# A change to a kernel

A Trainium2 kernel in raw Bass. Each change is traced through the code before it is run; then its result is given, and at the end why.

## The inputs

From the reference program:

~~~python
D_MODEL = 1024
BATCH = 1
SEQ = 1024
DEPTH = 1
DEC_BATCH = 8
DEC_SEQ = 8
PAST_LEN = 1024
PAGE_SIZE = 128
M_HEADS = 4
M_DQK = 128
M_DV = D_MODEL // M_HEADS
M_CHUNK = 64
A_HEADS = 16
A_KV = 4
A_HD = D_MODEL // A_HEADS
A_GROUP = A_HEADS // A_KV
WINDOW = 128
WIN_CACHE = min(WINDOW, PAST_LEN)
D_FF = 4 * D_MODEL
EPS = 1e-6
F_BIAS = 3.0
_SIZES = (M_HEADS * M_DQK, M_HEADS * M_DQK, M_HEADS * M_DV, M_HEADS * M_DV, M_HEADS, M_HEADS,
          A_HEADS * A_HD, A_KV * A_HD, A_KV * A_HD, D_MODEL, D_MODEL)
D_IN = 2 * M_HEADS * M_DQK + 2 * M_HEADS * M_DV + 2 * M_HEADS + A_HEADS * A_HD + 2 * A_KV * A_HD + 2 * D_MODEL
kernel_name = 'hybrid_mlstm_swa_sink_decoder_step'
_drawn_inputs = setup_inputs
def setup_inputs(seed: int = 0) -> dict:
    key = jax.random.key(seed)
    ks = jax.random.split(key, 20)
    nrm = lambda k, shape, scale: jax.random.normal(k, shape, jnp.float32) * scale
    b_i = nrm(ks[9], (DEPTH, M_HEADS), 0.1)
    b_f = F_BIAS + nrm(ks[10], (DEPTH, M_HEADS), 0.5)
    return {
        'x_prompt': nrm(ks[0], (BATCH, SEQ, D_MODEL), 1.0),
        'x_sample': nrm(ks[1], (DEC_BATCH, DEC_SEQ, D_MODEL), 1.0),
        'state_C': nrm(ks[2], (DEPTH, DEC_BATCH, M_HEADS, M_DQK, M_DV), 0.3),
        'state_n': nrm(ks[3], (DEPTH, DEC_BATCH, M_HEADS, M_DQK), 1.0),
        'state_m': jax.random.uniform(ks[4], (DEPTH, DEC_BATCH, M_HEADS), jnp.float32, -1.0, 1.0),
        'cache_k': nrm(ks[5], (DEPTH, DEC_BATCH, WIN_CACHE, A_KV, A_HD), 1.0),
        'cache_v': nrm(ks[6], (DEPTH, DEC_BATCH, WIN_CACHE, A_KV, A_HD), 1.0),
        'norm_attn': 1.0 + nrm(ks[7], (DEPTH, D_MODEL), 0.02),
        'w_in': nrm(ks[8], (DEPTH, D_MODEL, D_IN), D_MODEL ** -0.5),
        'b_gate': jnp.concatenate([b_i, b_f], axis=-1),
        'mlstm_norm': 1.0 + nrm(ks[11], (DEPTH, M_HEADS * M_DV), 0.02),
        'sinks': nrm(ks[12], (DEPTH, A_HEADS), 0.5),
        'w_out': nrm(ks[13], (DEPTH, D_MODEL, D_MODEL), D_MODEL ** -0.5),
        'norm_mlp': 1.0 + nrm(ks[14], (DEPTH, D_MODEL), 0.02),
        'w_up': nrm(ks[15], (DEPTH, D_MODEL, D_FF), D_MODEL ** -0.5),
        'w_down': nrm(ks[16], (DEPTH, D_FF, D_MODEL), D_FF ** -0.5),
        'norm_final': 1.0 + nrm(ks[17], (D_MODEL,), 0.02),
    }
def setup_inputs(seed=0):
    import zlib
    import numpy as np
    out = dict(_drawn_inputs(seed))
    spreads = {}
    factors = {'mlstm_norm': 21.572, 'sinks': 200.0, 'norm_mlp': 9.047, 'norm_final': 23.528}
    for name, (base, spread) in spreads.items():
        noise = np.random.default_rng([zlib.crc32(name.encode()), seed]).standard_normal(out[name].shape)
        drawn = base * np.exp(spread * noise) if base else spread * noise
        out[name] = __import__('jax').numpy.asarray(drawn.astype(out[name].dtype))
    for name, factor in factors.items():
        out[name] = (out[name] * factor).astype(out[name].dtype)
    return out
~~~

## The kernel

This version passes the check below. Parts that the changes do not touch are left out, as marked.

~~~python
from contextlib import ExitStack
import concourse.bass as bass
from concourse import mybir
F32 = mybir.dt.float32
F32R = mybir.dt.float32r
I32 = mybir.dt.int32
ALU = mybir.AluOpType
ACT = mybir.ActivationFunctionType
P = 128
D = 1024
SEQ = 1024
NSEQ = 8
DSEQ = 8
T = SEQ + NSEQ * DSEQ
NT = (T + P - 1) // P
KT = D // P
# ... lines 17 to 20 left out
HD = 64
NKV = 4
GRP = 4
WIN = 128
FF = 4096
EPS = 1e-6
BIG = 1e30
C_MQ = 0
C_MK = C_MQ + MH * DK
C_MV = C_MK + MH * DK
C_MO = C_MV + MH * DV
C_GATE = C_MO + MH * DV
C_AQ = C_GATE + 2 * MH
C_AK = C_AQ + D
C_AV = C_AK + NKV * HD
C_GA = C_AV + NKV * HD
C_GB = C_GA + D
WCOLS = 256
BLK = KT * (WCOLS + 8)
CHUNKS = [(0, 384), (384, 384), (768, 320)]
QK_SCALE = float(DK) ** -0.5
ATT_SCALE = float(HD) ** -0.5
NG = FF // WCOLS
# ... lines 44 to 53 left out
BLOCKS = block_list()
NPROJ = len(BLOCKS) - 4
NATURAL = ("v", "av", "out")
def n_units(b):
    return NT if BLOCKS[b][0] in NATURAL else 2 * len(CHUNKS)
FIRST_UNIT = [sum(n_units(x) for x in range(b)) for b in range(NPROJ + 1)]
PROJ_UNITS = FIRST_UNIT[NPROJ]
OUT_UNITS = 4 * NT
B_MLP = len(BLOCKS)
RING = 3
SPLIT_AT = 3
# ... lines 65 to 73 stand in the diff
    return [(b, u) for b in range(first, last + 1) for u in range(n_units(b))]
def spread(units, slots):
    n, out, at = sum(slots), [], 0
    for k in range(len(slots)):
        upto = -(-len(units) * sum(slots[:k + 1]) // n)
        out.append(units[at:upto])
        at = upto
# ... lines 81 to 84 left out
SLOTS = [[1, 1, 1] for _ in range(NT)]
SLOTS[SAMPLE_AT] = [1, 1, 1, 1]
SLOTS[NT - 1] = [1, 1]
def ml_fills(units, first):
    parts = spread(units, [first] + [n for x in SLOTS for n in x])
    out, at = [], 1
# ... lines 91 to 94 left out
FILL_ML = [ml_fills(units_of(4, 7), 2), ml_fills(units_of(8, 11), 1)]
# ... lines 96 to 126 left out
def layer_kernel(nc, x_prompt, x_sample, state_C, state_n, state_m, cache_k, cache_v, norm_attn, w_in, b_gate,
# ... lines 128 to 136 left out
    w_up_k = w_up[0].rearrange("(k p) c -> p k c", p=P)
    w_dn_k = w_down[0].rearrange("(k p) c -> p k c", p=P)
# ... lines 139 to 142 left out
    with ctx:
        def scope_alloc(stack):
            def alloc(name, shape, dt=F32):
                return stack.enter_context(nc.sbuf_tensor(name, shape, dt))
            return alloc
        sb = scope_alloc(ctx)
        def sem(name):
            return ctx.enter_context(nc.semaphore(name))
        bank = [ctx.enter_context(nc.psum_tensor(f"bank{n}", [P, 512], F32)) for n in range(8)]
# ... lines 152 to 154 left out
        gain_b = sb("gain_b", [P, D])
        with ExitStack() as s:
            raw = scope_alloc(s)("raw", [P, 2, BLK])
        w_lo = sb("w_lo", [P, 2, BLK], F32R)
        w_hi = sb("w_hi", [P, 2, BLK], F32R)
        xT_hi = sb("xT_hi", [P, KT, T], F32R)
        xT_lo = sb("xT_lo", [P, KT, T], F32R)
        stat = sb("stat", [P, 3, NT])
        rstd = sb("rstd", [P, 3, NT])
        neghalf = sb("neghalf", [P, 2])
# ... lines 165 to 170 stand in the diff
            xin = a("xin", [P, 3, D])
            xn = a("xn", [P, 2, D])
            junk = a("junk", [P, D])
        s = ExitStack()
        with s:
            a = scope_alloc(s)
            hT = a("hT", [P, KT, T])
# ... lines 178 to 192 left out
            with ExitStack() as s2:
                a2 = scope_alloc(s2)
# ... lines 195 to 212 left out
        with ExitStack() as s:
# ... lines 214 to 221 left out
            with ExitStack() as s2:
                a2 = scope_alloc(s2)
# ... lines 224 to 226 left out
            with ExitStack() as s2:
                a2 = scope_alloc(s2)
                kc = a2("kc", [P, 2, NKV * HD])
                vc = a2("vc", [P, 2, NKV * HD])
                kcT = a2("kcT", [P, 2, 2, P])
                sprob = a2("sprob", [P, 2, 192])
                spT = a2("spT", [P, 2, P])
# ... lines 234 to 248 stand in the diff
        w_hi_half = sem("w_hi_half")
        w_lo_done = sem("w_lo_done")
        gain_in = sem("gain_in")
        const_in = sem("const_in")
        consts = sem("consts")
        norm_sq = sem("norm_sq")
        norm_rs = sem("norm_rs")
        norm_xn = sem("norm_xn")
        norm_tp = sem("norm_tp")
        norm_hi = sem("norm_hi")
        norm_lo = sem("norm_lo")
        gemm_a = sem("gemm_a")
        free_a = sem("free_a")
        gemm_v = sem("gemm_v")
        free_v = sem("free_v")
# ... lines 264 to 334 left out
        mg_lo = sem("mg_lo")
        x2_in = [sem(f"x2_in{n}") for n in range(NT)]
        re_done = sem("re_done")
# ... lines 338 to 343 stand in the diff
        y_rdy = sem("y_rdy")
        out_dma = sem("out_dma")
        def w_view(t, b, k):
            n = WCOLS + 8 if b == 0 else WCOLS
# ... lines 348 to 361 left out
        RAW_AT = [16 * sum(RAW_DMAS[b % 2:b + 1:2]) for b in range(B_MLP)]
        RAW_ALL = RAW_AT[-2:]
        def by_group(v):
            return v.rearrange("t (g c) -> t g c", g=GRP)
        def cols(i):
            return slice(i * P, i * P + rows_of(i))
        def done_before(b):
            if b < NPROJ:
                return gemm_a, FIRST_UNIT[b + 1]
            return gemm_v, NT * (b - NPROJ + 1)
        S_PER = NT
        AQ_BLOCKS = (12, 14)
        GB_BLOCKS = (24, 25)
        def out_ring(m):
# ... lines 376 to 385 stand in the diff
            def load_block(b):
                kind = BLOCKS[b][0]
                if b >= 2:
                    sp.wait_ge(*done_before(b - 2))
                r = raw[:, b % 2, 0:KT * WCOLS].rearrange("p (k c) -> p k c", k=KT)
                if b == 0:
                    r = raw[:, b % 2, 0:BLK].rearrange("p (k c) -> p k c", k=KT)
                    sp.dma_start(r[:, :, 0:8], w_in_k[:, :, C_GATE:C_GATE + 8],
                                 allow_slow_non_contiguous=True).then_inc(raw_in[b % 2], 16)
                    sp.dma_start(r[:, :, 8:], w_in_k[:, :, C_MV:C_MV + DV]).then_inc(raw_in[b % 2], 16)
                elif kind in ("v", "mk", "mq", "av", "ak"):
                    c0 = {"v": C_MV, "mk": C_MK, "mq": C_MQ, "av": C_AV, "ak": C_AK}[kind]
                    c0 += WCOLS * (BLOCKS[b][1] if len(BLOCKS[b]) > 1 else 0)
                    sp.dma_start(r, w_in_k[:, :, c0:c0 + WCOLS]).then_inc(raw_in[b % 2], 16)
                elif kind == "out":
                    cq = BLOCKS[b][1]
                    src = w_out[0].rearrange("(p h g c) n -> h p c g n", p=2, h=2, g=GRP)
                    for h in range(2):
                        for p in range(2):
                            sp.dma_start(r[64 * h:64 * h + 64, GRP * p:GRP * p + GRP, :],
                                         src[h, p, :, :, cq * WCOLS:(cq + 1) * WCOLS]).then_inc(raw_in[b % 2], 16)
                else:
                    c0 = {"aq": C_AQ, "mo": C_MO, "ga": C_GA, "gb": C_GB}[kind]
                    _, p, gg = BLOCKS[b]
                    for h in range(2):
                        for g in range(2):
                            at = c0 + (2 * p + h) * 256 + (2 * gg + g) * HD
# ... lines 413 to 523 left out
            def sampled(fills):
# ... lines 525 to 549 left out
                for s in range(NSEQ):
                    at = slice(s * DSEQ, (s + 1) * DSEQ)
                    sp.dma_start(s_k[0, s, WIN - DSEQ:].rearrange("t h d -> t (h d)"),
                                 kout[at, 1, :]).then_inc(out_dma, 16)
                    sp.dma_start(s_v[0, s, WIN - DSEQ:].rearrange("t h d -> t (h d)"),
                                 avn[at, NT - 1, :]).then_inc(out_dma, 16)
# ... lines 556 to 567 left out
            sp.dma_start(gain_b[:, :], norm_mlp[0].partition_broadcast(P)).then_inc(gain_in, 16)
            load_block(NPROJ + 1)
            sp.wait_ge(mg_lo, NT)
            for i in range(NT):
# ... lines 572 to 599 stand in the diff
            sp.wait_ge(pc_out, 64)
            sp.wait_ge(cin_out[0], 2 * 16 * PAIRS)
            sp.wait_ge(cin_out[1], 2 * 16 * PAIRS)
# ... lines 603 to 606 left out
        def _(pe):
            def tr(out, in_, rows):
                return nc.tensor.transpose(out, in_, ident[0:rows, 0:rows])
            def norm_transposes(t, src):
                i = t % NT
                rows = rows_of(i)
                pe.wait_ge(norm_xn, t + 1)
# ... lines 614 to 920 left out
            for cq in range(4):
                b = NPROJ + cq
                pe.wait_ge(w_lo_done, b + 1)
                for i in range(NT):
# ... lines 925 to 927 left out
                    if m >= out_ring(m):
                        pe.wait_ge(free_v, m - out_ring(m) + 1)
                    step = 0
                    for k in range(KT):
                        for w, x in PASSES:
                            last = nc.tensor.matmul(bank[m % out_ring(m)][0:rows_of(i), 0:WCOLS], x[:, k, cols(i)],
                                                    w_view(w, b, k), start=(step == 0), stop=(step == 3 * KT - 1))
                            step += 1
# ... lines 936 to 1000 stand in the diff
            def link(ins):
                chain[0] += 1
                ins.then_inc(act_chain, 1)
                act.wait_ge(act_chain, chain[0])
            def split(b, half=None):
                act.wait_ge(raw_in[b % 2], RAW_AT[b])
                at = part_cols(b, half)
                nc.scalar.activation(w_hi[:, b % 2, at], raw[:, b % 2, at], ACT.Copy)\
                    .then_inc(w_hi_half if half == 0 else w_hi_done, 1)
            def square(t, src, to):
                rows = rows_of(tile_of(t))
                if t:
                    act.wait_ge(norm_sq, t)
                ins = nc.scalar.activation(to[0:rows, :], src, ACT.Square,
                                           accum_out=stat[0:rows, t // NT, t % NT:t % NT + 1])
                ins.then_inc(norm_sq, 1)
# ... lines 1017 to 1025 left out
            def read_unit(b, u):
                kind = BLOCKS[b][0]
                n = FIRST_UNIT[b] + u
                src = bank[BANK_OF[n]]
# ... lines 1030 to 1063 left out
                else:
                    c0, cn = CHUNKS[u % 3]
# ... lines 1066 to 1268 left out
            act.wait_ge(gemm_a, PROJ_UNITS)
            for i in range(NT):
# ... lines 1271 to 1274 left out
                nc.scalar.activation(xT_hi[:, :, cols(i)], hT[:, :, cols(i)], ACT.Copy).then_inc(mg_hi, 1)
# ... lines 1276 to 1278 left out
            def split_mlp(raw_n, slot):
                act.wait_ge(raw_in[slot], raw_n)
                n = KT * WCOLS
                nc.scalar.activation(w_hi[:, slot, 0:n], raw[:, slot, 0:n], ACT.Copy).then_inc(w_hi_done, 1)
            for i in range(NT):
                t = NT + i
                act.wait_ge(free_v, 3 * NT + i + 1)
                square(t, x2[0:rows_of(i), i, :], junk2)
                if i == 2:
                    split_mlp(RAW_ALL[0] + 16, 0)
# ... lines 1289 to 1323 stand in the diff
            chain = [0]
            def link(ins):
                chain[0] += 1
                ins.then_inc(dve_chain, 1)
                dve.wait_ge(dve_chain, chain[0])
            def split(b, half=None):
                if half == 0:
                    dve.wait_ge(w_hi_half, b - 1)
                else:
                    dve.wait_ge(w_hi_done, b + 1)
                at = part_cols(b, half)
                ins = nc.vector.tensor_tensor(w_lo[:, b % 2, at], raw[:, b % 2, at], w_hi[:, b % 2, at].bitcast(F32),
                                              ALU.subtract)
                if half != 0:
                    ins.then_inc(w_lo_done, 1)
            def normalise(t, src, dst, wait_slot):
# ... lines 1340 to 1345 left out
            def norm_tile(t, src, dst):
                def slot():
# ... lines 1348 to 1359 left out
            def gate_scans():
# ... lines 1361 to 1365 left out
                for b in range(NSEQ):
                    at = slice(SEQ + b * DSEQ, SEQ + (b + 1) * DSEQ)
# ... lines 1368 to 1392 left out
            def gate_columns():
                dve.wait_ge(gate_q4, 3)
                for b, i0, k, r in ((4, 0, 4, P), (5, 4, 4, P), (6, 8, 1, 64)):
                    for q in range(4):
                        if q != 1:
                            src = bank[b][0:r, 0:k * P].rearrange("t (i q h) -> t i q h", q=4, h=32)[:, :, q, 0:MH]
# ... lines 1399 to 1644 left out
            for i in range(NT):
# ... lines 1646 to 1648 left out
                nc.vector.tensor_tensor(xT_lo[:, :, cols(i)], hT[:, :, cols(i)], xT_hi[:, :, cols(i)].bitcast(F32),
                                        ALU.subtract).then_inc(mg_lo, 1)
            def split_mlp(count, slot):
# ... lines 1652 to 1658 stand in the diff
                        split(NPROJ + 1 + cq)
                    m = NT * cq + i
# ... lines 1661 to 1665 left out
                    dve.wait_ge(gemm_v, m + 1)
                    v = x2[0:r, i, cq * WCOLS:(cq + 1) * WCOLS]
                    nc.vector.tensor_tensor(v, bank[m % out_ring(m)][0:r, 0:WCOLS], v, ALU.add).then_inc(free_v, 1)
# ... lines 1669 to 1672 left out
                    if i >= 1:
                        norm_tile(NT + i - 1, x2[:, i - 1, :], ybuf)
                    if i == 4:
                        split_mlp(B_MLP + 1, 0)
                    if i >= 2:
                        rest_x(NT + i - 2)
# ... lines 1679 to 1726 stand in the diff
                def slot():
# ... lines 1728 to 1738 stand in the diff
                    final(n - 1)
            final(NT - 1)
        @block.gpsimd
        def _(pool):
            chain = [0]
            def link(ins):
                chain[0] += 1
                ins.then_inc(pool_chain, 1)
                pool.wait_ge(pool_chain, chain[0])
# ... lines 1748 to 1753 left out
            def rms(t):
                rows = rows_of(tile_of(t))
                pool.wait_ge(norm_sq, t + 1)
                v = rstd[0:rows, t // NT, t % NT:t % NT + 1]
                link(nc.gpsimd.tensor_scalar(v, stat[0:rows, t // NT, t % NT:t % NT + 1], 1.0 / D, EPS,
                                             ALU.mult, ALU.add))
                nc.gpsimd.tensor_tensor(v, v, neghalf[0:rows, 0:1], ALU.pow).then_inc(norm_rs, 1)
# ... lines 1761 to 1796 left out
            def ml_keys(s):
# ... lines 1798 to 1802 left out
                for hh in range(2):
                    ins = nc.gpsimd.tensor_tensor(kwz[:, hh, :, :],
# ... lines 1805 to 1841 left out
            for u in range(2 * HALF):
# ... lines 1843 to 1845 left out
                                        pattern=[[0, GRP], [1, P]], channel_multiplier=-1).then_inc(at_p1, 1)
                if at_unit(u)[0]:
# ... lines 1848 to 1854 stand in the diff
_OUTS = [(1, SEQ, D), (NSEQ, DSEQ, D), (1, 1, MH, DK, DV), (1, 1, MH, DK), (1, 1, MH),
         (1, 1, WIN, NKV, HD), (1, 1, WIN, NKV, HD), (1, NSEQ, MH, DK, DV), (1, NSEQ, MH, DK), (1, NSEQ, MH),
         (1, NSEQ, WIN, NKV, HD), (1, NSEQ, WIN, NKV, HD)]
def kernel(**inputs):
# ... lines 1859 to 1864 left out
    for name in _INS:
        a = _np.ascontiguousarray(inputs[name])
        arrays[f"in_{name}"] = a
        args.append(nc.dram_tensor(f"in_{name}", a.shape, _mybir.dt.from_np(a.dtype), kind="ExternalInput").ap())
    for i, shape in enumerate(_OUTS):
        args.append(nc.dram_tensor(f"out_{i}", shape, _mybir.dt.float32, kind="ExternalOutput").ap())
# ... lines 1871 to 1873 left out
~~~

## The check

Each version is built for the chip and then run in the instruction-level simulator with its race detector on. The run must end, and the outputs must be finite and agree with the reference within bounds. A version can fail by a data race, a semaphore race, a deadlock, NaN or inf, wrong values, a read of memory that it has not written, or a refusal by the build. The simulator fills memory that was never written with NaN and refuses most reads of bytes that still belong to an earlier tile. The race detector takes semaphore waits and drains, with what follows from them, as order. Queue order serves between TensorE's matmuls and transposes, except in the row-tile case below; on another engine it does not order a compute instruction's write after an earlier compute instruction's read, whatever the distance. It also counts as data races, when nothing orders them, two engines on one PSUM bank and 32-partition quadrant, reads included; two matmuls from different row tiles of one tiling mode into one bank and quadrant; and two Pool instructions in which different Q7 cores both read or both write the same 16 partitions, the cores being counted from each operand's start partition. A wait on an engine's compute instruction covers its earlier compute instructions. Most reads of SBUF or PSUM bytes last written under another tensor's name are refused, padding included.

## Change 1, to the kernel above

~~~diff
--- before.py
+++ after.py
@@ -65,9 +65,42 @@
 NB = SEQ // P
 MASKW = WIN + (2 * NSEQ - 1) * DSEQ
 UP_UNITS = 2 * len(CHUNKS)
-DN_UNITS = 2 * NT
+LAST_UNITS = 2 * NT
 DN_ORDER = [NT - 1] + list(range(NT - 1))
 NS = NSEQ * DSEQ
+FIRST_ORDER = [(0, 0), (0, 1), (0, 2), (1, 1), (1, 2), (1, 0)]
+UP_ORDER = [(0, 1), (0, 2), (1, 1), (1, 2), (0, 0), (1, 0)]
+HT = SEQ // 2
+HB = HT // P
+HD2 = D // 2
+LAST = NG - 1
+A11, A12, A22, A21, S1, S2, S3, S4 = 0, 1, 2, 3, 3, 4, 5, 6
+B11, B12, B21, B22, T1, T2, T3, T4 = range(8)
+PLACE = ["P1 0", "P5 0", "P5 1", "P1 1", "P5 2", "P5 3", "P1 2", "N 0", "N 1", "P1 3", "P7 0", "P7 1", "P7 2", "P2 0",
+         "P7 3", "P6 0", "P6 1", "P2 1", "P6 2", "P6 3", "P4 0", "P2 2", "P4 1", "P4 2", "P4 3", "P2 3",
+         "P3 0", "P3 1", "P3 2", "P3 3"]
+BY_POOL = [x for x in PLACE if x[:2] in ("P1", "P2")]
+BY_DVE = [x for x in PLACE if x[:2] not in ("P1", "P2")]
+DN_UNITS, DN_READS, DN_COPIES = len(PLACE), len(BY_DVE), len(BY_POOL)
+BANKS = 6
+def up_unit_of(g, u):
+    return (FIRST_ORDER if isinstance(g, int) and g == 0 else UP_ORDER)[u]
+def unit_bank(g, u):
+    return u if isinstance(g, int) and g == 0 and u < 2 else 2 + u
+def hid_parts(g, u):
+    tile, c = up_unit_of(g, u)
+    c0, cn = CHUNKS[c]
+    out = []
+    if tile:
+        if c0 < SEQ:
+            out.append((A12 * HT + c0, c0, min(cn, SEQ - c0)))
+    else:
+        if c0 < HT:
+            out.append((A11 * HT + c0, c0, min(cn, HT - c0)))
+        if isinstance(g, int) and g == LAST and c0 + cn > HT:
+            lo = max(c0, HT)
+            out.append((A21 * HT + lo - HT, lo, min(c0 + cn, SEQ) - lo))
+    return tile, out, max(c0 + cn - SEQ, 0)
 def tile_of(t):
     return t % NT if t < 2 * NT else DN_ORDER[t % NT]
 def units_of(first, last):
@@ -165,6 +198,27 @@
         mnorm = sb("mnorm", [P, KT])
         sink_b = sb("sink_b", [P, 16])
         sink_s = sb("sink_s", [P, 1])
+        with ExitStack() as s:
+            a = scope_alloc(s)
+            x2 = a("x2", [P, NT, D])
+            with ExitStack() as s2:
+                a2 = scope_alloc(s2)
+                ybuf = a2("ybuf", [P, 2, D])
+                junk2 = a2("junk2", [P, D])
+            e5 = a("e5", [P, 4, HD2])
+            e6 = a("e6", [P, 4, HD2])
+            e1 = a("e1", [P, 4, HD2])
+            hf = a("hf", [P, 2, T])
+            a_hi = a("a_hi", [P, 7 * HT], F32R)
+            with ExitStack() as s2:
+                sf = scope_alloc(s2)("sf", [P, 7, HT])
+            a_lo = a("a_lo", [P, 7 * HT], F32R)
+            smp = a("smp", [P, 2, 2 * NS], F32R)
+            t_hi = a("t_hi", [P, 4 * HD2], F32R)
+            with ExitStack() as s2:
+                tf = scope_alloc(s2)("tf", [P, 4 * HD2])
+            t_lo = a("t_lo", [P, 4 * HD2], F32R)
+            relu = a("relu", [P, 2, 384])
         sig = sb("sig", [P, 2, 384])
         with ExitStack() as s:
             a = scope_alloc(s)
@@ -234,15 +288,6 @@
                 o2 = a2("o2", [P, P])
                 qsmp = a2("qsmp", [P, 2, NSEQ, GRP, DSEQ])
                 sst = a2("sst", [P, 2, 6])
-        with ExitStack() as s:
-            a = scope_alloc(s)
-            x2 = a("x2", [P, NT, D])
-            hid_hi = a("hid_hi", [P, 2, 2, T + NS], F32R)
-            hid_lo = a("hid_lo", [P, 2, 2, T], F32R)
-            relu = a("relu", [P, 2, 384])
-            sqr = a("sqr", [P, 2, 384])
-            ybuf = a("ybuf", [P, 2, D])
-            junk2 = a("junk2", [P, D])
         x_in = [sem(f"x_in{n}") for n in range(3)]
         raw_in = [sem(f"raw_in{n}") for n in range(2)]
         w_hi_done = sem("w_hi_done")
@@ -338,6 +383,16 @@
         hi_done = sem("hi_done")
         sq_done = sem("sq_done")
         lo_done = sem("lo_done")
+        up_lo = sem("up_lo")
+        t_f = sem("t_f")
+        t_h = sem("t_h")
+        t_l = sem("t_l")
+        s_f = sem("s_f")
+        s_h = sem("s_h")
+        s_l = sem("s_l")
+        free_c = sem("free_c")
+        c_added = sem("c_added")
+        joined = sem("joined")
         y_out = [sem(f"y_out{n}") for n in range(2)]
         folded = sem("folded")
         folded_in = sem("folded_in")
@@ -376,10 +431,33 @@
             return 8 if m < 3 * NT else 4
         def at_unit(u):
             return u % (2 * NB) // 2, u // (2 * NB), u % 2
+        def a_tile(t, n, q):
+            return t[:, n * HT + q * P:n * HT + (q + 1) * P]
+        def b_part(n, lo):
+            if n >= T1:
+                return (t_lo if lo else t_hi)[:, (n - T1) * HD2:(n - T1 + 1) * HD2]
+            return (w_lo if lo else w_hi)[:, 1, n * HD2:(n + 1) * HD2]
+        def made(g, name):
+            return g * DN_UNITS + (OUT_UNITS + PLACE.index(name) + 1)
+        def read(g, n):
+            return g * DN_READS + (OUT_UNITS + n)
         def score_bank(u, half):
             return bank[2 + 2 * (u % 2) + half]
         def prev_count(u):
             return u + 1 - 2 * (at_unit(u)[1] + 1)
+        def join_first(engine, link, q):
+            two = slice(q, q + 2)
+            hi = x2[:, HB + q:HB + q + 2, HD2:D]
+            link(engine.tensor_tensor(e6[:, two, :], e6[:, two, :], e1[:, two, :], ALU.add))
+            engine.tensor_tensor(x2[:, two, 0:HD2], x2[:, two, 0:HD2], e1[:, two, :], ALU.add)
+            link(engine.tensor_tensor(hi, hi, e6[:, two, :], ALU.add))
+            link(engine.tensor_tensor(e6[:, two, :], e6[:, two, :], e5[:, two, :], ALU.add))
+        def join_second(engine, link, q):
+            two = slice(q, q + 2)
+            lo, hi = x2[:, HB + q:HB + q + 2, 0:HD2], x2[:, HB + q:HB + q + 2, HD2:D]
+            link(engine.tensor_tensor(lo, lo, hi, ALU.add))
+            engine.tensor_tensor(hi, hi, e5[:, two, :], ALU.add)
+            return engine.tensor_tensor(x2[:, two, HD2:D], x2[:, two, HD2:D], e6[:, two, :], ALU.add)
         block = ctx.enter_context(nc.Block())
         @block.sync
         def _(sp):
@@ -572,28 +650,23 @@
                 sp.dma_start(x2[0:rows_of(i), i, :], x_rows(i)).then_inc(x2_in[i], 16)
             load_block(NPROJ + 2)
             load_block(NPROJ + 3)
-            def up_dma(g, slot):
-                sp.dma_start(raw[:, slot, 0:KT * WCOLS].rearrange("p (k c) -> p k c", k=KT),
-                             w_up_k[:, :, bass.ds(g * WCOLS, WCOLS)]).then_inc(raw_in[slot], 16)
+            def up_dma(g):
+                sp.dma_start(raw[:, 0, 0:KT * WCOLS].rearrange("p (k c) -> p k c", k=KT),
+                             w_up_k[:, :, bass.ds(g * WCOLS, WCOLS)]).then_inc(raw_in[0], 16)
             def dn_dma(g):
-                sp.dma_start(raw[:, 0, 0:2 * D].rearrange("p (k c) -> p k c", k=2),
-                             w_dn_k[:, bass.ds(2 * g, 2), :]).then_inc(raw_in[0], 16)
+                sp.dma_start(raw[:, 1, 0:2 * D].rearrange("p (k c) -> p k c", k=2),
+                             w_dn_k[:, bass.ds(2 * g, 2), :]).then_inc(raw_in[1], 16)
             sp.wait_ge(gemm_v, 3 * NT)
-            up_dma(0, 0)
+            up_dma(0)
             sp.wait_ge(gemm_v, OUT_UNITS)
-            up_dma(1, 1)
-            sp.wait_ge(gemm_a, PROJ_UNITS + UP_UNITS)
             dn_dma(0)
-            with sp.Fori(2, NG) as g:
+            with sp.Fori(1, NG) as g:
                 sp.wait_ge(gemm_a, g * UP_UNITS + PROJ_UNITS)
-                up_dma(g, 1)
-                sp.wait_ge(gemm_v, g * DN_UNITS + (OUT_UNITS - DN_UNITS))
-                dn_dma(g - 1)
-            sp.wait_ge(norm_xn, 2 * NT)
+                up_dma(g)
+                sp.wait_ge(gemm_v, g * DN_UNITS + OUT_UNITS)
+                dn_dma(g)
+            sp.wait_ge(c_added, LAST * DN_COPIES)
             sp.dma_start(gain_b[:, :], norm_final.partition_broadcast(P)).then_inc(gain_in, 16)
-            sp.wait_ge(gemm_a, PROJ_UNITS + UP_UNITS * NG)
-            sp.dma_start(raw[:, 1, 0:2 * D].rearrange("p (k c) -> p k c", k=2),
-                         w_dn_k[:, 2 * (NG - 1):2 * NG, :]).then_inc(raw_in[1], 16)
             for n, i in enumerate(DN_ORDER):
                 sp.wait_ge(y_rdy, n + 1)
                 sp.dma_start(y_rows(i), ybuf[0:rows_of(i), n % 2, :]).then_inc(y_out[n % 2], 16)
@@ -936,65 +1009,133 @@
                     last.then_inc(gemm_v, 1)
                     if cq == 3 and i >= 2:
                         norm_transposes(NT + i - 2, ybuf)
-            def up_unit(g, u, slot, hslot):
-                tile, (c0, cn) = u // 3, CHUNKS[u % 3]
-                n = hslot * UP_UNITS + u
-                pe.wait_ge(free_a, g * UP_UNITS + (PROJ_UNITS + u - 3))
+            def up_unit(g, u):
+                tile, c = up_unit_of(g, u)
+                c0, cn = CHUNKS[c]
+                if not isinstance(g, int) or g:
+                    name = PLACE[u - BANKS]
+                    if name in BY_DVE:
+                        pe.wait_ge(free_v, read(g, BY_DVE.index(name) + 1 - DN_READS))
+                    else:
+                        pe.wait_ge(free_c, g * DN_COPIES + (BY_POOL.index(name) + 1 - DN_COPIES))
                 step = 0
                 for k in range(KT):
                     for w, x in PASSES:
                         last = nc.tensor.matmul(
-                            bank[n % 4][:, 0:cn], w[:, slot, k * WCOLS + tile * P:k * WCOLS + (tile + 1) * P],
+                            bank[unit_bank(g, u)][:, 0:cn], w[:, 0, k * WCOLS + tile * P:k * WCOLS + (tile + 1) * P],
                             x[:, k, c0:c0 + cn], start=(step == 0), stop=(step == 3 * KT - 1))
                         step += 1
                 last.then_inc(gemm_a, 1)
-            def up(g, wait_b, slot, hslot):
-                pe.wait_ge(w_lo_done, wait_b)
+            def up(g):
+                pe.wait_ge(up_lo, g + 1)
                 for u in range(UP_UNITS):
-                    up_unit(g, u, slot, hslot)
-            def down(g, wait_b, slot, hslot):
-                pe.wait_ge(w_lo_done, wait_b)
+                    up_unit(g, u)
+            def take_bank(g, name):
+                m = PLACE.index(name)
+                if m < BANKS:
+                    pe.wait_ge(free_a, g * UP_UNITS + (PROJ_UNITS + m + 1))
+                elif PLACE[m - BANKS] in BY_DVE:
+                    pe.wait_ge(free_v, read(g, BY_DVE.index(PLACE[m - BANKS]) + 1))
+                else:
+                    pe.wait_ge(free_c, g * DN_COPIES + (BY_POOL.index(PLACE[m - BANKS]) + 1))
+                return bank[2 + m % BANKS]
+            def product(g, name, a, b):
+                q = int(name[-1])
+                out = take_bank(g, name)
+                nc.tensor.matmul(out[:, :], a_tile(a_hi, a, q), b_part(b, False), start=True, stop=False)
+                nc.tensor.matmul(out[:, :], a_tile(a_lo, a, q), b_part(b, False), start=False, stop=False)
+                nc.tensor.matmul(out[:, :], a_tile(a_hi, a, q), b_part(b, True), start=False,
+                                 stop=True).then_inc(gemm_v, 1)
+            def sampled_rows(out, half):
+                for k in range(2):
+                    for w in (w_hi, w_lo):
+                        last = nc.tensor.matmul(out[:, :], smp[:, k, :],
+                                                w[:, 1, k * D + half * HD2:k * D + (half + 1) * HD2],
+                                                start=(k == 0 and w is w_hi), stop=(k == 1 and w is w_lo))
+                last.then_inc(gemm_v, 1)
+            def down(g):
+                pe.wait_ge(lo_done, g * UP_UNITS + (UP_UNITS - 1))
+                pe.wait_ge(w_lo_done, g + (B_MLP + 1))
+                product(g, "P1 0", A11, B11)
+                pe.wait_ge(t_l, g + 1)
+                pe.wait_ge(s_l, g * 4 + 1)
+                product(g, "P5 0", S1, T1)
+                product(g, "P5 1", S1, T1)
+                product(g, "P1 1", A11, B11)
+                product(g, "P5 2", S1, T1)
+                product(g, "P5 3", S1, T1)
+                product(g, "P1 2", A11, B11)
+                sampled_rows(take_bank(g, "N 0"), 0)
+                sampled_rows(take_bank(g, "N 1"), 1)
+                product(g, "P1 3", A11, B11)
+                pe.wait_ge(s_l, g * 4 + 2)
+                product(g, "P7 0", S3, T3)
+                product(g, "P7 1", S3, T3)
+                product(g, "P7 2", S3, T3)
+                pe.wait_ge(lo_done, g * UP_UNITS + UP_UNITS)
+                product(g, "P2 0", A12, B21)
+                product(g, "P7 3", S3, T3)
+                pe.wait_ge(s_l, g * 4 + 3)
+                product(g, "P6 0", S2, T2)
+                product(g, "P6 1", S2, T2)
+                product(g, "P2 1", A12, B21)
+                product(g, "P6 2", S2, T2)
+                product(g, "P6 3", S2, T2)
+                product(g, "P4 0", A22, T4)
+                product(g, "P2 2", A12, B21)
+                product(g, "P4 1", A22, T4)
+                product(g, "P4 2", A22, T4)
+                product(g, "P4 3", A22, T4)
+                product(g, "P2 3", A12, B21)
+                pe.wait_ge(s_l, g * 4 + 4)
+                product(g, "P3 0", S4, B22)
+                product(g, "P3 1", S4, B22)
+                product(g, "P3 2", S4, B22)
+                product(g, "P3 3", S4, B22)
+            def last_down():
+                g = LAST
+                pe.wait_ge(w_lo_done, g + (B_MLP + 1))
                 pe.wait_ge(lo_done, g * UP_UNITS + UP_UNITS)
                 for n, i in enumerate(DN_ORDER):
-                    if i == NT - 1:
-                        passes, at = ((w_hi, hid_hi), (w_lo, hid_hi)), slice(SEQ, SEQ + P)
-                    else:
-                        passes, at = ((w_hi, hid_hi), (w_hi, hid_lo), (w_lo, hid_hi)), cols(i)
                     for half in range(2):
-                        d = hslot * DN_UNITS + 2 * n + half
-                        pe.wait_ge(free_v, g * DN_UNITS + (OUT_UNITS + 2 * n + half - 3))
+                        d = 2 * n + half
+                        if d < BANKS:
+                            pe.wait_ge(free_a, g * UP_UNITS + PROJ_UNITS + d + 1)
+                        else:
+                            pe.wait_ge(free_v, read(g, d - BANKS + 1))
+                        out = bank[2 + d % BANKS]
+                        if i == NT - 1:
+                            sampled_rows(out, half)
+                            continue
                         step = 0
-                        for k in range(2):
-                            for w, x in passes:
-                                last = nc.tensor.matmul(
-                                    bank[4 + d % 4][:, :], x[:, hslot, k, at],
-                                    w[:, slot, k * D + half * 512:k * D + half * 512 + 512],
-                                    start=(step == 0), stop=(step == 2 * len(passes) - 1))
+                        for a, b in (((A11, A21)[i // HB], B11 + half), ((A12, A22)[i // HB], B21 + half)):
+                            for x, lo in ((a_hi, False), (a_lo, False), (a_hi, True)):
+                                last = nc.tensor.matmul(out[:, :], a_tile(x, a, i % HB), b_part(b, lo),
+                                                        start=(step == 0), stop=(step == 5))
                                 step += 1
                         last.then_inc(gemm_v, 1)
-                    if n == 1 and isinstance(g, int) and g == NG - 1:
-                        pe.wait_ge(free_v, g * DN_UNITS + OUT_UNITS + 2)
+                    if n == 1:
+                        pe.wait_ge(free_v, read(g, 2))
                         for half in range(2):
                             nc.tensor.matmul(bank[half][0:NS, :], ident[:, NS:P],
                                              x2[:, NT - 1, half * 512:half * 512 + 512],
                                              start=True, stop=True).then_inc(folded, 1)
-            pe.wait_ge(w_lo_done, B_MLP + 1)
+            pe.wait_ge(up_lo, 1)
             pe.wait_ge(norm_lo, 2 * (NT + 3))
-            up_unit(0, 0, 0, 0)
+            up_unit(0, 0)
             norm_transposes(2 * NT - 2, ybuf)
             pe.wait_ge(norm_lo, 2 * (NT + 6))
-            up_unit(0, 1, 0, 0)
+            up_unit(0, 1)
             norm_transposes(2 * NT - 1, ybuf)
             pe.wait_ge(norm_lo, 4 * NT)
             for u in range(2, UP_UNITS):
-                up_unit(0, u, 0, 0)
-            with pe.Fori(0, NG // 2 - 1) as it:
-                for x in range(2):
-                    up(it * 2 + (1 + x), it * 4 + (B_MLP + 2 + 2 * x), 1, (1 + x) % 2)
-                    down(it * 2 + x, it * 4 + (B_MLP + 3 + 2 * x), 0, x)
-            up(NG - 1, B_MLP + 2 * NG - 2, 1, 1)
-            down(NG - 2, B_MLP + 2 * NG - 1, 0, 0)
-            down(NG - 1, B_MLP + 2 * NG, 1, 1)
+                up_unit(0, u)
+            down(0)
+            with pe.Fori(1, LAST) as g:
+                up(g)
+                down(g)
+            up(LAST)
+            last_down()
         @block.scalar
         def _(act):
             chain = [0]
@@ -1289,35 +1430,69 @@
                 if i >= 1:
                     round_x(t - 1)
             round_x(2 * NT - 1)
-            def read_up(g, hslot, raw_n, slot):
+            def split_hid(g, u):
+                tile, parts, m = hid_parts(g, u)
+                c0 = CHUNKS[up_unit_of(g, u)[1]][0]
+                for to, at, n in parts:
+                    ins = nc.scalar.activation(a_hi[:, to:to + n], relu[:, u % 2, at - c0:at - c0 + n], ACT.Square)
+                if m:
+                    ins = nc.scalar.activation(smp[:, tile, 0:m], relu[:, u % 2, SEQ - c0:SEQ - c0 + m], ACT.Square)
+                ins.then_inc(hi_done, 1)
+            def round_sum(g, n):
+                act.wait_ge(s_f, g * 4 + (n - S1 + 1))
+                nc.scalar.activation(a_hi[:, n * HT:(n + 1) * HT], sf[:, n, :], ACT.Copy).then_inc(s_h, 1)
+            def read_up(g):
+                sums = not isinstance(g, int) or g < LAST
                 for u in range(UP_UNITS):
-                    tile, (c0, cn) = u // 3, CHUNKS[u % 3]
-                    n = hslot * UP_UNITS + u
+                    cn = CHUNKS[up_unit_of(g, u)[1]][1]
                     act.wait_ge(gemm_a, g * UP_UNITS + (PROJ_UNITS + u + 1))
-                    if u >= 2:
+                    if u >= 2 or not isinstance(g, int) or g:
                         act.wait_ge(lo_done, g * UP_UNITS + (u - 1))
-                    elif not isinstance(g, int) or g:
-                        act.wait_ge(lo_done, g * UP_UNITS + (u - 1))
-                    nc.scalar.activation(relu[:, u % 2, 0:cn], bank[n % 4][:, 0:cn], ACT.Relu).then_inc(free_a, 1)
+                    nc.scalar.activation(relu[:, u % 2, 0:cn], bank[unit_bank(g, u)][:, 0:cn],
+                                         ACT.Relu).then_inc(free_a, 1)
                     act.wait_ge(free_a, g * UP_UNITS + (PROJ_UNITS + u + 1))
-                    nc.scalar.activation(hid_hi[:, hslot, tile, c0:c0 + cn], relu[:, u % 2, 0:cn],
-                                         ACT.Square).then_inc(hi_done, 1)
+                    split_hid(g, u)
                     if u == 1:
-                        split_mlp(raw_n, slot)
-            read_up(0, 0, RAW_ALL[1] + 16, 1)
-            with act.Fori(0, NG // 2 - 1) as it:
-                for x in range(2):
-                    g = it * 2 + (1 + x)
-                    read_up(g, (1 + x) % 2, it * 32 + (RAW_ALL[0] + 32 + 16 * x), 0)
-                    split_mlp(it * 32 + (RAW_ALL[1] + 32 + 16 * x), 1)
-            g = NG - 1
-            read_up(g, 1, RAW_ALL[0] + 16 * NG, 0)
-            split_mlp(RAW_ALL[1] + 16 * NG, 1)
+                        split_mlp(g * 16 + (RAW_ALL[1] + 16), 1)
+                    if u == 2 and sums:
+                        act.wait_ge(t_f, g * 4 + 4)
+                        nc.scalar.activation(t_hi[:, :], tf[:, :], ACT.Copy).then_inc(t_h, 1)
+                    if u == (3 if not isinstance(g, int) or g else 4) and sums:
+                        round_sum(g, S1)
+                    if u == 4 and sums:
+                        round_sum(g, S2)
+                        round_sum(g, S3)
+            def copy_product(g, name):
+                e = BY_POOL.index(name)
+                act.wait_ge(gemm_v, made(g, name))
+                if e >= 2 or not isinstance(g, int) or g:
+                    act.wait_ge(c_added, g * DN_COPIES + (e - 1))
+                at = (e % 2) * HD2
+                nc.scalar.activation(gain_b[:, at:at + HD2], bank[2 + PLACE.index(name) % BANKS][:, :],
+                                     ACT.Copy).then_inc(free_c, 1)
+            def read_down(g):
+                copy_product(g, "P1 0")
+                copy_product(g, "P1 1")
+                round_sum(g, S4)
+                copy_product(g, "P1 2")
+                copy_product(g, "P1 3")
+                split_mlp(g * 16 + (RAW_ALL[0] + 32), 0)
+                copy_product(g, "P2 0")
+                copy_product(g, "P2 1")
+                copy_product(g, "P2 2")
+                copy_product(g, "P2 3")
+            read_up(0)
+            act.wait_ge(norm_xn, 2 * NT)
+            read_down(0)
+            with act.Fori(1, LAST) as g:
+                read_up(g)
+                read_down(g)
+            read_up(LAST)
             for n, i in enumerate(DN_ORDER):
                 if i == NT - 1:
                     act.wait_ge(folded_in, 2)
                 else:
-                    act.wait_ge(free_v, OUT_UNITS + DN_UNITS * g + 2 * n + 2)
+                    act.wait_ge(free_v, read(LAST, 2 * n + 2))
                 square(2 * NT + n, x2[0:rows_of(i), i, :], junk2)
         @block.vector
         def _(dve):
@@ -1652,7 +1827,7 @@
                 dve.wait_ge(w_hi_done, count)
                 n = KT * WCOLS
                 nc.vector.tensor_tensor(w_lo[:, slot, 0:n], raw[:, slot, 0:n], w_hi[:, slot, 0:n].bitcast(F32),
-                                        ALU.subtract).then_inc(w_lo_done, 1)
+                                        ALU.subtract).then_inc(w_lo_done if slot else up_lo, 1)
             for cq in range(4):
                 for i in range(NT):
                     if i == 3 and cq < 3:
@@ -1679,48 +1854,96 @@
             norm_tile(2 * NT - 1, x2[0:rows_of(NT - 1), NT - 1, :], ybuf)
             rest_x(2 * NT - 2)
             rest_x(2 * NT - 1)
-            def hidden(g, hslot, count, slot):
+            def rest_sum(n):
+                at = slice(n * HT, (n + 1) * HT)
+                nc.vector.tensor_tensor(a_lo[:, at], sf[:, n, :], a_hi[:, at].bitcast(F32), ALU.subtract).then_inc(s_l, 1)
+            def hidden(g):
+                sums = not isinstance(g, int) or g < LAST
                 for u in range(UP_UNITS):
-                    tile, (c0, cn) = u // 3, CHUNKS[u % 3]
+                    tile, parts, m = hid_parts(g, u)
+                    c0, cn = CHUNKS[up_unit_of(g, u)[1]]
                     dve.wait_ge(free_a, g * UP_UNITS + (PROJ_UNITS + u + 1))
-                    nc.vector.tensor_tensor(sqr[:, u % 2, 0:cn], relu[:, u % 2, 0:cn], relu[:, u % 2, 0:cn],
+                    if u == 0 and (not isinstance(g, int) or g):
+                        dve.wait_ge(s_f, g * 4)
+                    nc.vector.tensor_tensor(hf[:, tile, c0:c0 + cn], relu[:, u % 2, 0:cn], relu[:, u % 2, 0:cn],
                                             ALU.mult).then_inc(sq_done, 1)
                     dve.wait_ge(sq_done, g * UP_UNITS + (u + 1))
                     dve.wait_ge(hi_done, g * UP_UNITS + (u + 1))
-                    n = min(cn, SEQ - c0)
-                    ins = nc.vector.tensor_tensor(hid_lo[:, hslot, tile, c0:c0 + n], sqr[:, u % 2, 0:n],
-                                                  hid_hi[:, hslot, tile, c0:c0 + n].bitcast(F32), ALU.subtract)
-                    if n < cn:
-                        ins = nc.vector.tensor_tensor(hid_hi[:, hslot, tile, T:T + NS], sqr[:, u % 2, n:cn],
-                                                      hid_hi[:, hslot, tile, SEQ:T].bitcast(F32), ALU.subtract)
+                    for to, at, n in parts:
+                        ins = nc.vector.tensor_tensor(a_lo[:, to:to + n], hf[:, tile, at:at + n],
+                                                      a_hi[:, to:to + n].bitcast(F32), ALU.subtract)
+                    if m:
+                        ins = nc.vector.tensor_tensor(smp[:, tile, NS:NS + m], hf[:, tile, SEQ:SEQ + m],
+                                                      smp[:, tile, 0:m].bitcast(F32), ALU.subtract)
                     ins.then_inc(lo_done, 1)
-                    if u == 1:
-                        split_mlp(count, slot)
-            def accumulate(g, hslot, n):
+                    if u == 2:
+                        if sums:
+                            dve.wait_ge(t_f, g * 4 + 4)
+                        split_mlp(g * 2 + (B_MLP + 2), 1)
+                    if not sums:
+                        if u == 0:
+                            dve.wait_ge(c_added, LAST * DN_COPIES)
+                            join_first(nc.vector, link, 0)
+                        elif u == 1:
+                            join_second(nc.vector, link, 0)
+                        continue
+                    if u == 3:
+                        dve.wait_ge(t_h, g + 1)
+                        nc.vector.tensor_tensor(t_lo[:, :], tf[:, :], t_hi[:, :].bitcast(F32),
+                                                ALU.subtract).then_inc(t_l, 1)
+                    if u == 4:
+                        dve.wait_ge(s_h, g * 4 + 1)
+                        dve.wait_ge(s_f, g * 4 + 2)
+                        rest_sum(S1)
+                        dve.wait_ge(s_h, g * 4 + 3)
+                        rest_sum(S3)
+                if sums:
+                    dve.wait_ge(s_f, g * 4 + 4)
+                    rest_sum(S2)
+            def add(g, name, v, first=False):
+                dve.wait_ge(gemm_v, made(g, name))
+                src = bank[2 + PLACE.index(name) % BANKS][:, :]
+                if first:
+                    nc.vector.tensor_copy(v, src).then_inc(free_v, 1)
+                else:
+                    nc.vector.tensor_tensor(v, src, v, ALU.add).then_inc(free_v, 1)
+            def half_of(i, half):
+                return x2[:, i, half * HD2:(half + 1) * HD2]
+            def collect(g):
+                first = isinstance(g, int) and g == 0
+                for q in range(4):
+                    add(g, f"P5 {q}", e5[:, q, :], first)
+                add(g, "N 0", half_of(NT - 1, 0))
+                add(g, "N 1", half_of(NT - 1, 1))
+                dve.wait_ge(s_h, g * 4 + 4)
+                rest_sum(S4)
+                for q in range(4):
+                    add(g, f"P7 {q}", half_of(HB + q, 1))
+                for q in range(4):
+                    add(g, f"P6 {q}", e6[:, q, :], first)
+                for q in range(4):
+                    add(g, f"P4 {q}", half_of(HB + q, 0))
+                for q in range(4):
+                    add(g, f"P3 {q}", half_of(q, 1))
+            def accumulate(n):
                 i = DN_ORDER[n]
                 for half in range(2):
-                    d = hslot * DN_UNITS + 2 * n + half
-                    dve.wait_ge(gemm_v, g * DN_UNITS + (OUT_UNITS + 2 * n + half + 1))
-                    v = x2[:, i, half * 512:half * 512 + 512]
-                    nc.vector.tensor_tensor(v, bank[4 + d % 4][:, :], v, ALU.add).then_inc(free_v, 1)
+                    d = 2 * n + half
+                    dve.wait_ge(gemm_v, LAST * DN_UNITS + OUT_UNITS + d + 1)
+                    v = half_of(i, half)
+                    nc.vector.tensor_tensor(v, bank[2 + d % BANKS][:, :], v, ALU.add).then_inc(free_v, 1)
             def fold():
                 for half in range(2):
                     dve.wait_ge(folded, half + 1)
                     v = x2[0:NS, NT - 1, half * 512:half * 512 + 512]
                     nc.vector.tensor_tensor(v, bank[half][0:NS, :], v, ALU.add).then_inc(folded_in, 1)
-            hidden(0, 0, B_MLP + 2, 1)
-            with dve.Fori(0, NG // 2 - 1) as it:
-                for x in range(2):
-                    hidden(it * 2 + (1 + x), (1 + x) % 2, it * 4 + (B_MLP + 3 + 2 * x), 0)
-                    for i in range(NT):
-                        accumulate(it * 2 + x, x, i)
-                        if i == 4:
-                            split_mlp(it * 4 + (B_MLP + 4 + 2 * x), 1)
-            hidden(NG - 1, 1, B_MLP + 2 * NG - 1, 0)
-            for i in range(NT):
-                accumulate(NG - 2, 0, i)
-                if i == 4:
-                    split_mlp(B_MLP + 2 * NG, 1)
+            hidden(0)
+            collect(0)
+            with dve.Fori(1, LAST) as g:
+                hidden(g)
+                collect(g)
+            hidden(LAST)
+            dve.wait_ge(joined, 1)
             dve.wait_ge(gain_in, 48)
             def final(n):
                 i = DN_ORDER[n]
@@ -1728,11 +1951,11 @@
                     if n >= 2:
                         dve.wait_ge(y_out[n % 2], 16 * (n // 2))
                 normalise(2 * NT + n, x2[0:rows_of(i), i, :], ybuf, slot).then_inc(y_rdy, 1)
-            accumulate(NG - 1, 1, 0)
-            accumulate(NG - 1, 1, 1)
+            accumulate(0)
+            accumulate(1)
             fold()
             for n in range(2, NT):
-                accumulate(NG - 1, 1, n)
+                accumulate(n)
                 if n <= 3:
                     final(n - 2)
                 if n >= 3:
@@ -1848,7 +2071,60 @@
                     pool.wait_ge(at_p1, u + 1)
                     nc.gpsimd.affine_select(out=raw_p, in_=raw_p, compare_op=ALU.is_ge, fill=0.0, base=-1,
                                             pattern=[[0, GRP], [-1, P]], channel_multiplier=1).then_inc(at_p0, 1)
-            for t in range(NT, 3 * NT):
+            for t in range(NT, 2 * NT):
+                rms(t)
+            def weight_sums(g):
+                b = raw[:, 1, 0:4 * HD2].rearrange("p (n c) -> p n c", n=4)
+                t = tf[:, :].rearrange("p (n c) -> p n c", n=4)
+                pool.wait_ge(raw_in[1], g * 16 + (RAW_ALL[1] + 16))
+                nc.gpsimd.tensor_tensor(t[:, 0, :], b[:, B12, :], b[:, B11, :], ALU.subtract).then_inc(t_f, 1)
+                nc.gpsimd.tensor_tensor(t[:, 2, :], b[:, B22, :], b[:, B12, :], ALU.subtract).then_inc(t_f, 1)
+                pool.wait_ge(t_f, g * 4 + 1)
+                nc.gpsimd.tensor_tensor(t[:, 1, :], b[:, B22, :], t[:, 0, :], ALU.subtract).then_inc(t_f, 1)
+                pool.wait_ge(t_f, g * 4 + 3)
+                nc.gpsimd.tensor_tensor(t[:, 3, :], b[:, B21, :], t[:, 1, :], ALU.subtract).then_inc(t_f, 1)
+            def hidden_sums(g):
+                pool.wait_ge(sq_done, g * UP_UNITS + (4 if not isinstance(g, int) or g else 5))
+                nc.gpsimd.tensor_tensor(sf[:, S1, :], hf[:, 0, HT:SEQ], hf[:, 1, HT:SEQ], ALU.add).then_inc(s_f, 1)
+                pool.wait_ge(sq_done, g * UP_UNITS + 5)
+                pool.wait_ge(s_f, g * 4 + 1)
+                nc.gpsimd.tensor_tensor(sf[:, S2, :], sf[:, S1, :], hf[:, 0, 0:HT], ALU.subtract).then_inc(s_f, 1)
+                nc.gpsimd.tensor_tensor(sf[:, S3, :], hf[:, 0, 0:HT], hf[:, 0, HT:SEQ], ALU.subtract).then_inc(s_f, 1)
+                pool.wait_ge(sq_done, g * UP_UNITS + 6)
+                pool.wait_ge(s_f, g * 4 + 2)
+                nc.gpsimd.tensor_tensor(sf[:, S4, :], hf[:, 1, 0:HT], sf[:, S2, :], ALU.subtract).then_inc(s_f, 1)
+            def add_product(g, name):
+                e, q = BY_POOL.index(name), int(name[-1])
+                pool.wait_ge(free_c, g * DN_COPIES + (e + 1))
+                at = (e % 2) * HD2
+                v = e1[:, q, :] if name[:2] == "P1" else x2[:, q, 0:HD2]
+                nc.gpsimd.tensor_tensor(v, gain_b[:, at:at + HD2], v, ALU.add).then_inc(c_added, 1)
+            def split_up(g):
+                pool.wait_ge(w_hi_done, g * 2 + (B_MLP + 3))
+                n = KT * WCOLS
+                nc.gpsimd.tensor_tensor(w_lo[:, 0, 0:n], raw[:, 0, 0:n], w_hi[:, 0, 0:n].bitcast(F32),
+                                        ALU.subtract).then_inc(up_lo, 1)
+            def step(g):
+                weight_sums(g)
+                hidden_sums(g)
+                for q in range(4):
+                    add_product(g, f"P1 {q}")
+                split_up(g)
+                for q in range(4):
+                    add_product(g, f"P2 {q}")
+            pool.wait_ge(norm_xn, 2 * NT)
+            pool.wait_ge(norm_sq, 2 * NT)
+            nc.gpsimd.memset(e1[:, :, :], 0.0)
+            lo, hi = x2[:, HB:2 * HB, 0:HD2], x2[:, HB:2 * HB, HD2:D]
+            link(nc.gpsimd.tensor_tensor(lo, lo, hi, ALU.subtract))
+            step(0)
+            with pool.Fori(1, LAST) as g:
+                step(g)
+            pool.wait_ge(free_v, read(LAST, 0))
+            pool.wait_ge(c_added, LAST * DN_COPIES)
+            join_first(nc.gpsimd, link, 2)
+            join_second(nc.gpsimd, link, 2).then_inc(joined, 1)
+            for t in range(2 * NT, 3 * NT):
                 rms(t)
 _INS = ["x_prompt", "x_sample", "state_C", "state_n", "state_m", "cache_k", "cache_v", "norm_attn", "w_in", "b_gate",
         "mlstm_norm", "sinks", "w_out", "norm_mlp", "w_up", "w_down", "norm_final"]
~~~

### Trace

1. Hunks in order.
- Constants: `LAST_UNITS`, `PLACE` (30 products over 6 banks), `BY_POOL` (8), `BY_DVE` (22), up orders, `hid_parts`.
- SBUF: x2 scope moved ahead of `sig`; new `e5 e6 e1 hf a_hi sf a_lo smp t_hi tf t_lo`; `hid_hi`, `hid_lo`, `sqr` gone.
- Ten semaphores; helpers `made`, `read`, `join_first`, `join_second`.
- SP: up weights always slot 0, down weights slot 1. PE: seven products per group, plain last group.
- ACT: hidden parts, sum rounding, product copies through `gain_b`. DVE: residues, collection, joins. Pool: weight and hidden sums, P1/P2 adds, `split_up`, joins.

2. Algebra. T1=B12-B11, T2=B22-T1, T3=B22-B12, and `t[:, 3, :]` is B21-T2. S1=A21+A22, S2=S1-A11, S3=A11-A21, S4=A12-S2. This is Winograd's form with the sign of P4 turned. Before the loop `lo - hi` goes into lo. At the join, hi gains P1+P6 on top of P7; lo+hi then gives residual+P4+P1+P6+P7, which is C21. Hi plus e5 is C22, e6+e1+e5 plus P3 is C12, and e1 plus P2 is C11. All four are right. `raw` as (k c) gives quarters B11,B12,B21,B22 in order 0..3.

3. Space. Printed sizes: gain_b 4096, w_lo over raw 16896, w_hi 16896, xT pair 69632: 107520. The scope: x2 36864, e5/e6/e1 24576, hf 8704, a_hi 14336, a_lo over sf 14336, smp 1024, t_hi 8192, t_lo 8192, relu 3072: 119296. Sum 226816 against 229376 active, leaving 2560 for small constants, some of them left out. The Trainium skill gives about 208 KiB usable once the descriptor scratch is reserved; that would be exceeded. Whether this build reserves it is set in lines not printed. Letting x2 cover `sig` (3072) is just what brings the printed sum under 229376. The question stays open as a risk.

4. Bank ring. 30 is a multiple of 6, so product m uses bank 2+m%6 in every group. Up unit u of g≥1 uses bank 2+u and waits on PLACE[24+u]: u=0 on P4 3 through free_v, u=1 on P2 3 with free_c ≥ 8g, u=2..5 on P3 0..3. Group 0 uses banks 0,1,4,5,6,7; products 0 and 1 take banks 2 and 3, last out-projection banks, whose DVE reads precede the transposes of the last tile. Are up units 2..5 in banks 4..7 clear of transposes? `pe.wait_ge(norm_lo, 4 * NT)` stands before them.

5. Counts. `collect` reads P5,N,P7,P6,P4,P3: the order of BY_DVE, so read(g,n) matches. `read_down` copies in BY_POOL order. w_hi_done: up(0) is B_MLP+1, down(0) B_MLP+2, up(1) B_MLP+3; DVE waits 2g+B_MLP+2 and Pool 2g+B_MLP+3. At g=15 DVE waits B_MLP+32, correct. raw_in[0] reaches RAW_ALL[0]+16(g+1), so 16g+32 is group g+1. up_lo is first DVE's, then Pool's; Pool's first follows up_dma(1), which follows PE's first up units, so no wait can be met by the wrong increment.

6. Hidden sums. S1 needs chunks 1 and 2 of both tiles. In UP_ORDER those are units 0..3, so 4; in FIRST_ORDER units 1..4, so 5. `4 if not isinstance(g, int) or g else 5` gives 5 for group 0 and 4 in the loop. ACT rounds S1 at u=4 and u=3 respectively. S2 needs (0,0), present by count 5; S4 needs (1,0), count 6. No read of an unwritten hf.

7. Aliases. sf and a_lo share bytes by index. S1 is residued after `s_f, g*4+2`, when S2 has read it; S2 after `g*4+4`, when S4 has read it. ACT's copy precedes each through s_h (S1,S2,S3,S4). s_l order is S1,S3,S2,S4, and PE's waits 1,2,3,4 take S1,S3,S2,S4. tf is overwritten as t_lo after t_h, which follows all four t_f. In groups 0 to 14 raw slot 1 becomes w_lo only after `dve.wait_ge(t_f, g * 4 + 4)`; slot 0, from group 1 on, by `split_up` after ACT's split.

8. Reuse across groups. a_hi, a_lo and smp are rewritten after gemm_a of the next group, which PE issues after all of down(g). tf is rewritten after raw_in[1], itself after `gemm_v, g * DN_UNITS + OUT_UNITS`. hf waits `s_f, g * 4`: 4 at g=1, 60 at g=15. relu waits lo_done 6g+u-1, which covers the slot's last reader. In the last group A21 uses index 3, S1's old place, written under a_hi and a_lo again.

9. gain_b staging. Copy e waits c_added 8g+e-1, so the copy two back has been added. The first copy is after `norm_xn, 2 * NT`; the final-norm reload is after c_added 120. e5 covers ybuf and e6 begins over junk2; their first writes follow products issued after the transposes. At the end ybuf is written after `joined`, and junk2 after folded_in or later free_v.

10. Joins. Could DVE's join at u=1 read x2 still under its own P3 add? Its wait on sq_done of that group comes later on DVE than those adds, and covers them. The e1 values are covered by c_added 120. Pool waits read(15,0). The two take q 0..1 and 2..3, disjoint; `joined` precedes accumulation. Pool's opening subtraction follows norm_sq and norm_xn 18.

11. Deadlock, g=1. PE product 6 needs the P1 0 copy; ACT reaches it after read_up. ACT's S4 needs sq_done 12, already met by DVE's unit 5. DVE's S4 needs ACT past P1 1, product 3. Product 12 needs the P1 2 copy, which needs Pool's first add. ACT's `split_mlp` for slot 0 needs up(g) finished only. No cycle.

12. Operands. Pool touches SBUF alone. PE reads F32R tensors written as F32R by ACT, DVE or Pool. sampled_rows has a 128-column stationary, and `hid_parts` always gives at least one instruction. Last group, chunk 1: A11 gets 128 columns, A21 256; chunk 2: A21 gets 256, samples 64.

13. Earlier buffers. The scope now reaches 25088 bytes further than before, over earlier phases' buffers. pc_out and cin_out are awaited at the end; whether those sources lie below the new tensors is left out, so no finding rests there.

14. Weighing. No printed line fails. The riskiest new access is the in-place residue of S2 over sf, closed by `dve.wait_ge(s_f, g * 4 + 4)`. The remaining doubts are the tight space and unseen outgoing DMAs. The forecast is a pass.

Verdict before the run: it passes the check (chance of passing: 72 in 100).

### Result

The version passed the check. It also gave the right result on a Trainium2 chip.

## Why change 1 passed

A near version failed with a data race:

~~~text
RaceCondition: Single-core race (core 0)
READ(xT_hi) without proper synchronization with prior op WRITE(xT_hi) which is Activation instruction #746, but this READ is only synchronized with Activation instructions through #745.
Prior Instruction I-9618 : ACT Activation wait:S[gemm_v]>=33 out=[dt.float32r@xT_hi_set+640:[[8704, 128], [1088, 4], [1, 128]]] in=[dt.float32@bank4_set:[[512, 128], [1, 512]], 0, 1, 0] func=ActivationFunctionType.Copy  update:S[norm_hi]++1
[cut]
~~~

From that version to this one (the hunks that bear on the fault; 5 others are left out):

~~~diff
--- before.py
+++ after.py
@@ -69,4 +69,5 @@
 DN_ORDER = [NT - 1] + list(range(NT - 1))
 NS = NSEQ * DSEQ
+FIRST_ORDER = [(0, 0), (0, 1), (0, 2), (1, 1), (1, 2), (1, 0)]
 UP_ORDER = [(0, 1), (0, 2), (1, 1), (1, 2), (0, 0), (1, 0)]
 HT = SEQ // 2
@@ -83,8 +84,10 @@
 DN_UNITS, DN_READS, DN_COPIES = len(PLACE), len(BY_DVE), len(BY_POOL)
 BANKS = 6
+def up_unit_of(g, u):
+    return (FIRST_ORDER if isinstance(g, int) and g == 0 else UP_ORDER)[u]
 def unit_bank(g, u):
     return u if isinstance(g, int) and g == 0 and u < 2 else 2 + u
 def hid_parts(g, u):
-    tile, c = UP_ORDER[u]
+    tile, c = up_unit_of(g, u)
     c0, cn = CHUNKS[c]
     out = []
@@ -1008,8 +1011,12 @@
                         norm_transposes(NT + i - 2, ybuf)
             def up_unit(g, u):
-                tile, c = UP_ORDER[u]
+                tile, c = up_unit_of(g, u)
                 c0, cn = CHUNKS[c]
                 if not isinstance(g, int) or g:
-                    pe.wait_ge(free_v, read(g, u + 1 - BANKS))
+                    name = PLACE[u - BANKS]
+                    if name in BY_DVE:
+                        pe.wait_ge(free_v, read(g, BY_DVE.index(name) + 1 - DN_READS))
+                    else:
+                        pe.wait_ge(free_c, g * DN_COPIES + (BY_POOL.index(name) + 1 - DN_COPIES))
                 step = 0
                 for k in range(KT):
~~~

The easiest place to break is the start of the up projection, which begins before the whole normed input is in `xT_hi` and `xT_lo`. PE waits `pe.wait_ge(norm_lo, 2 * (NT + 3))`, 24, before unit 0; `2 * (NT + 6)`, 30, before unit 1; and `4 * NT`, 36, before the rest. At two counts a tile, these cover columns 0 to 383, 0 to 767, and everything.

`FIRST_ORDER` begins (0, 0), (0, 1), so group 0 reads chunk 0 (0 to 383), then chunk 1 (384 to 767), exactly what each wait covers.

The near version used `UP_ORDER` in group 0 too. Its unit 0 was (0, 1), reading columns 384 to 767 behind the wait sized for 0 to 383. The message names the ACT write of `xT_hi_set+640`, which is columns 640 to 767 of tile 5, inside chunk 1. The READ is not named: likely unit 0's matmul, ordered through #745 by earlier waits but not with #746. `up_unit_of` removes this.

The rule is the checker's, in the message: the read needs a wait that covers the write.

By the printed code the near version's PE wait `read(g, u + 1 - BANKS)` was also short. For u=0 it gave -5 where P4 3 needs -4, and for u=1 it left out ACT's copy of P2 3. No run shows that; the new lines cover both.

The trace in hindsight. The forecast was right, but the trace did not reach the place that decided the near case. Step 4 quotes `pe.wait_ge(norm_lo, 4 * NT)` only for the banks of units 2 to 5. No step sets the columns that units 0 and 1 read against the waits of 24 and 30, so the reason for `FIRST_ORDER` is missing; step 6 recounts only its effect on S1. Step 4's bank waits, P4 3 and `free_c ≥ 8g`, are right and are what the near version lacked.



Step 3's space doubt and step 13's doubt over earlier buffers, both resting on left-out lines, are settled for this build and simulator run; the separate chip run gave the right result.

To carry over. When a change reorders the units of a product that starts while its input is still being written, recount each early wait against the columns that the unit now in that place reads, and each bank wait against the product that last used the bank.
